# A change to a kernel

A Trainium2 kernel in Tile for eight cores. Each change is traced through the code before it is run; then its result is given, and at the end why.

## The inputs

From the reference program:

~~~python
D_MODEL = 1024
BATCH = 1
SEQ = 256
DEPTH = 1
DEC_BATCH = 1
DEC_SEQ = 256
PAST_LEN = 128
GRID_W = 64
NA_HEADS = 16
NA_HEAD_DIM = 64
NA_WIDTH = NA_HEADS * NA_HEAD_DIM
WIN_R = 8
WIN_C = 16
QCB = WIN_C
KCB = 2 * WIN_C
NCB = GRID_W // QCB
SSD_EXPAND = 2
D_INNER = SSD_EXPAND * D_MODEL
SSD_HEAD_DIM = 64
SSD_HEADS = D_INNER // SSD_HEAD_DIM
SSD_GROUPS = 8
SSD_STATE = 128
SSD_CONV = 5
SSD_CHUNK = 128
CONV_CH = D_INNER + 2 * SSD_GROUPS * SSD_STATE
MEM_TOKENS = 256
MEM_HEADS = 4
MEM_HEAD_DIM = 256
MEM_WIDTH = MEM_HEADS * MEM_HEAD_DIM
N_BRANCH = 3
D_FF = 2816
IN_SIZES = (NA_WIDTH, NA_WIDTH, NA_WIDTH, MEM_WIDTH, D_INNER, CONV_CH, 2 * SSD_HEADS, N_BRANCH * D_MODEL)
IN_WIDTH = 3 * NA_WIDTH + MEM_WIDTH + D_INNER + CONV_CH + 2 * SSD_HEADS + N_BRANCH * D_MODEL
RMS_EPS = 1e-6
NEG_INF = -1e30
kernel_name = 'hybrid_na_ssd_memory_encoder'
_first_inputs = setup_float32
_narrow_inputs = setup_float32
~~~

The reference program's inputs, by name, type and shape, before any split over the cores:

~~~text
x_prompt: bfloat16 [1, 256, 1024]
x_sample: bfloat16 [1, 256, 1024]
mem_prompt: bfloat16 [1, 256, 1024]
mem_sample: bfloat16 [1, 256, 1024]
ffn1_norm: bfloat16 [1, 1024]
ffn1_w_gate: bfloat16 [1, 1024, 2816]
ffn1_w_up: bfloat16 [1, 1024, 2816]
ffn1_w_down: bfloat16 [1, 2816, 1024]
mix_norm: bfloat16 [1, 1024]
w_in: bfloat16 [1, 1024, 13376]
na_q_norm: bfloat16 [1, 64]
na_k_norm: bfloat16 [1, 64]
na_rpb: bfloat16 [1, 16, 15, 31]
conv_w: bfloat16 [1, 5, 4096]
conv_b: bfloat16 [1, 4096]
dt_bias_f: bfloat16 [1, 32]
dt_bias_b: bfloat16 [1, 32]
a_log_f: bfloat16 [1, 32]
a_log_b: bfloat16 [1, 32]
ssd_d: bfloat16 [1, 32]
ssd_norm: bfloat16 [1, 2048]
mem_norm: bfloat16 [1, 1024]
w_mem_kv: bfloat16 [1, 1024, 2048]
mem_q_norm: bfloat16 [1, 256]
mem_k_norm: bfloat16 [1, 256]
w_br_na: bfloat16 [1, 1024, 1024]
w_br_ssd: bfloat16 [1, 2048, 1024]
w_br_mem: bfloat16 [1, 1024, 1024]
w_out: bfloat16 [1, 1024, 1024]
ffn2_norm: bfloat16 [1, 1024]
ffn2_w_gate: bfloat16 [1, 1024, 2816]
ffn2_w_up: bfloat16 [1, 1024, 2816]
ffn2_w_down: bfloat16 [1, 2816, 1024]
~~~

## The kernel

This version passes the check below. Parts that the changes do not touch are left out, as marked.

~~~python
import numpy as np
import concourse.bass as bass
import concourse.tile as tile
from concourse import mybir
BF = mybir.dt.bfloat16
F32 = mybir.dt.float32
F32R = mybir.dt.float32r
I32 = mybir.dt.int32
AF = mybir.ActivationFunctionType
ALU = mybir.AluOpType
AX = mybir.AxisListType
ALL = ("core_a", "core_b", "hbm")
G8 = [list(range(8))]
EPS = 1e-6
O_Q, O_K, O_V, O_QM, O_Z, O_XS, O_B, O_C, O_DT, O_G = (
    0, 1024, 2048, 3072, 4096, 6144, 8192, 9216, 10240, 10304)
MJ = (128, 128, 96)
def input_shard_spec():
    col = (None, None, ALL)
    return {
        "ffn1_w_gate": col, "ffn1_w_up": col, "ffn1_w_down": col,
        "ffn2_w_gate": col, "ffn2_w_up": col, "ffn2_w_down": col,
        "w_br_na": col, "w_br_ssd": col, "w_br_mem": col, "w_out": col,
        "mix_norm": (None, ALL), "ffn2_norm": (None, ALL), "ssd_norm": (None, ALL),
        "dt_bias_f": (None, ALL), "dt_bias_b": (None, ALL),
        "a_log_f": (None, ALL), "a_log_b": (None, ALL), "ssd_d": (None, ALL),
        "na_rpb": (None, ALL, None, None),
    }
def host_constants():
# ... lines 30 to 33 left out
    one = np.ones((128, 128), np.float32)
# ... lines 35 to 38 left out
    na = np.tile(na, (2, 4))
    flip = np.kron(np.eye(2), np.eye(64)[::-1]).astype(np.float32)
    return np.concatenate([ident, tri_f, one, tri_b, na, flip], 1).astype(mybir.dt.np(BF))
def kernel(tc: tile.TileContext, ins: dict, outs: list) -> None:
    nc = tc.nc
    V, S, PE, Q, GP = nc.vector, nc.scalar, nc.tensor, nc.sync, nc.gpsimd
# ... lines 45 to 49 left out
    with ExitStack() as es:
# ... lines 51 to 54 left out
        def W(shape, name, dt=BF):
            return wp.tile(shape, dt, name=name)
        def A(shape, name, dt=BF):
            return ap.tile(shape, dt, name=name)
        def T(s, shape, name, dt=BF, bufs=2, tag=None):
            tag = f"{tag or name}_{s}"
            return tp.tile(shape, dt, name=f"{name}_{s}", tag=tag, bufs=bufs)
        def K1(s, shape, name, dt=F32):
            return T(s, shape, name, dt, 4 if s < 2 else 2, "k1")
        def K2(s, shape, name, dt=F32):
            return T(s, shape, name, dt, 2, "k2")
        def KH(s, shape, name, dt=BF):
            return T(s, shape, name, dt, 4 if s < 2 else 2, "kh")
        def P(s, shape, name, dt=F32):
            return pm.tile(shape, dt, name=f"p_{name}{s}", tag=f"p{s}", bufs=3 if s < 2 else 2)
        with tc.block(name='main', schedule_with_timeline_sim=True):
            with ExitStack() as es2:
# ... lines 72 to 74 left out
                def after(d, other, why):
                    tc.add_manual_dep(d.ins, other.ins.name,
                                      mybir.DependencyInfo(mybir.DependencyClass.Sync, mybir.DependencyReason.DATA),
                                      reason=why)
                def ld(out, in_):
                    d = Q.dma_start(out=out, in_=in_)
                    if len(hist) >= 3:
                        after(d, hist[-3], "bounded load queue")
                    hist.append(d)
                    return d
                pending = []
                def later(out, in_):
                    pending.append((out, in_))
                def release(n, trigger=None):
                    for _ in range(min(n, len(pending))):
                        d = ld(*pending.pop(0))
                        if trigger is not None:
                            after(d, trigger, "exchange first")
                def bcast_row(row, n, parts=128):
                    return bass.AP(tensor=row.tensor, offset=row.offset, ap=[[0, parts], [1, n]])
# ... lines 95 to 99 left out
                def load_tok(src, s):
                    t = ap.tile([128, 2, 1024], BF, name=f"xt{s}", tag=f"xt{s}")
                    ld(t[:], src[0].rearrange("(a p) d -> p a d", p=128))
                    return t
                wg, wu, wd = [None, None], [None, None], [None, None]
                def bcast_row(row, n, parts=128):
                    return bass.AP(tensor=row.tensor, offset=row.offset, ap=[[0, parts], [1, n]])
# ... lines 107 to 111 left out
                def load_tok(src, s):
                    t = ap.tile([128, 2, 1024], BF, name=f"xt{s}", tag=f"xt{s}")
                    ld(t[:], src[0].rearrange("(a p) d -> p a d", p=128))
                    return t
                wg, wu, wd = [None, None], [None, None], [None, None]
                def load_gu(i, put=ld):
                    n = f"ffn{i + 1}_w_"
                    t = wp.tile([128, 6144], BF, name="wgu", tag="wgu")
                    wg[i] = t[:, 0:2816].rearrange("p (a f) -> p a f", a=8)
                    wu[i] = t[:, 2816:5632].rearrange("p (a f) -> p a f", a=8)
                    put(wg[i], ins[n + "gate"][0].rearrange("(a p) f -> p a f", p=128))
                    put(wu[i], ins[n + "up"][0].rearrange("(a p) f -> p a f", p=128))
                def load_d(i, put=ld):
                    wd[i] = wp.tile([128, 8, 3, 128], BF, name="wd", tag="wd")
                    w = ins[f"ffn{i + 1}_w_down"][0].rearrange("(r q) c -> q r c", r=8)
                    put(wd[i][:, :, 0:2, :], w[0:256].rearrange("(p j) r c -> p r j c", j=2))
                    put(wd[i][0:96, :, 2, :], w[256:352])
                xt = [None, None]
                xt[0] = load_tok(x_ins[0], 0)
                Q.dma_start(out=nrow[0:8, :], in_=ins["ffn1_norm"][0:1, :].rearrange("o (k c) -> (o k) c", k=8))
                Q.dma_start(out=idb[:], in_=consts[:, 0:128])
                rows = W([34, 128], "rows")
                D = GP
                D.dma_start(out=nrow[8:16, :], in_=ins["mem_norm"][0:1, :].rearrange("o (k c) -> (o k) c", k=8))
                cw = ins["conv_w"][0]
                D.dma_start(out=rows[0:10, :], in_=cw[:, bass.ds(pid * 256, 256)].rearrange("t (j c) -> t j c", j=2))
                D.dma_start(out=rows[10:15, :], in_=cw[:, bass.ds(pid * 128 + 2048, 128)])
                D.dma_start(out=rows[15:20, :], in_=cw[:, bass.ds(pid * 128 + 3072, 128)])
                cb = ins["conv_b"][0:1]
                D.dma_start(out=rows[20:22, :], in_=cb[:, bass.ds(pid * 256, 256)].rearrange("o (j c) -> (o j) c", j=2))
                D.dma_start(out=rows[22:23, :], in_=cb[:, bass.ds(pid * 128 + 2048, 128)])
                D.dma_start(out=rows[23:24, :], in_=cb[:, bass.ds(pid * 128 + 3072, 128)])
                D.dma_start(out=rows[24:25, :], in_=ins["mix_norm"][0:1, :])
                D.dma_start(out=rows[25:26, :], in_=ins["ffn2_norm"][0:1, :])
                D.dma_start(out=rows[26:28, :], in_=ins["ssd_norm"][0:1, :].rearrange("o (j c) -> (o j) c", j=2))
                for i, n in enumerate(("na_q_norm", "na_k_norm")):
                    gsrc = ins[n][0:1, :]
                    D.dma_start(out=rows[28 + i:29 + i, :].rearrange("o (e c) -> o e c", e=2),
                                in_=bass.AP(tensor=gsrc.tensor, offset=gsrc.offset, ap=[[64, 1], [0, 2], [1, 64]]))
                D.dma_start(out=rows[30:32, :], in_=ins["mem_q_norm"][0:1, :].rearrange("o (j c) -> (o j) c", j=2))
                D.dma_start(out=rows[32:34, :], in_=ins["mem_k_norm"][0:1, :].rearrange("o (j c) -> (o j) c", j=2))
                dtb = W([128, 8], "dtb")
                alg = W([128, 8], "alg")
                for i, d in enumerate("fb"):
                    D.dma_start(out=dtb[:, 4 * i:4 * i + 4], in_=bcast_row(ins[f"dt_bias_{d}"][0:1, :], 4))
                    D.dma_start(out=alg[:, 4 * i:4 * i + 4], in_=bcast_row(ins[f"a_log_{d}"][0:1, :], 4))
                Dcol = W([128, 2], "Dcol")
                dsrc = ins["ssd_d"][0:1, :]
                for e in range(2):
                    D.dma_start(out=Dcol[64 * e:64 * e + 64, :],
                                in_=bass.AP(tensor=dsrc.tensor, offset=dsrc.offset + e, ap=[[0, 64], [2, 2]]))
                load_gu(0)
                xt[1] = load_tok(x_ins[1], 1)
                load_d(0)
                cst = T(1, [128, 768], "cst", BF, 1, "zs")
                ld(cst[:], consts[:, 128:896])
                xo = T(0, [128, 4, 128], "xo", BF, 1, "s_x1")
                for s in range(2):
                    ld(xo[:, 2 * s:2 * s + 2, :],
                       x_ins[s][0][:, bass.ds(pid * 128, 128)].rearrange("(a p) d -> p a d", p=128))
                win = ins["w_in"][0].rearrange("(a p) f -> p a f", p=128)
                wtok = W([128, 8, 392], "wtok")
                wch = W([128, 8, 9 * 128], "wch")
                wqm = W([128, 8, 256], "wqm")
                wdt = T(0, [128, 8, 64], "wdt", BF, 1, "s_x0")
                later(wdt[:], win[:, :, O_DT:O_DT + 64])
                for i, o in enumerate((O_Q, O_K, O_V)):
                    later(wtok[:, :, i * 128:(i + 1) * 128], win[:, :, bass.ds(pid * 128 + o, 128)])
                later(wch[:, :, 512:640], win[:, :, bass.ds(pid * 128 + O_B, 128)])
                later(wch[:, :, 640:768], win[:, :, bass.ds(pid * 128 + O_C, 128)])
                later(wch[:, :, 256:512], win[:, :, bass.ds(pid * 256 + O_XS, 256)])
                rpbt = T(0, [64, 2, 448], "rpbt", BF, 1, "zs")
                rsrc = ins["na_rpb"][0]
                for h in range(2):
                    Q.dma_start(out=rpbt[:, h, :].rearrange("p (r c) -> p r c", r=7),
                                in_=bass.AP(tensor=rsrc.tensor, offset=rsrc.offset + h * 465 + 4 * 31 - 48,
                                            ap=[[1, 64], [31, 7], [1, 64]]))
                later(wch[:, :, 0:256], win[:, :, bass.ds(pid * 256 + O_Z, 256)])
                memt = wp.tile([128, 6144], BF, name="memt", tag="wgu")
                mt = memt[:, 0:4096].rearrange("p (s a d) -> p s a d", s=2, a=2)
                um = memt[:, 4096:6144].rearrange("p (k t) -> p k t", k=8)
                for s in range(2):
                    later(mt[:, s], m_ins[s][0].rearrange("(a p) d -> p a d", p=128))
                wkv = wp.tile([128, 8, 512], BF, name="wkv", tag="wkv")
                wkv_in = ins["w_mem_kv"][0].rearrange("(a p) f -> p a f", p=128)
                later(wkv[:, :, 0:256], wkv_in[:, :, bass.ds(head * 256, 256)])
                later(wkv[:, :, 256:512], wkv_in[:, :, bass.ds(head * 256 + 1024, 256)])
                later(wqm[:], win[:, :, bass.ds(head * 256 + O_QM, 256)])
                for b in range(3):
                    later(wch[:, :, (6 + b) * 128:(7 + b) * 128], win[:, :, bass.ds(pid * 128 + O_G + 1024 * b, 128)])
                onec = W([128, 1], "onec")
                V.memset(onec[:], 1.0)
                onef = W([128, 128], "onef", F32R)
                one32 = K1(1, [128, 128], "one32")
                V.memset(one32[:], 1.0)
                V.tensor_copy(onef[:], one32[:])
                with tc.high_priority():
                    warm = W([128, 512], "warm")
                    V.memset(warm[:], 0.0)
                    wps = P(1, [128, 512], "warm")
                    for _ in range(6):
                        PE.matmul(wps[:], warm[:, 0:128], warm[:], start=True, stop=True)
                gcol = W([128, 16], "gcol", F32)
                def gain_cols(i):
                    gps = P(0, [128, 16], "g", BF)
                    PE.transpose(gps[:, 0:8], nrow[0:8, :], idb[0:8, 0:8]) if i == 0 else \
                        PE.transpose(gps[:], nrow[:], idb[0:16, 0:16])
                    V.tensor_copy(gcol[:, 8 * i:8 * i + 8], gps[:, 8 * i:8 * i + 8])
                gain_cols(0)
                idf_ = W([128, 128], "idf", F32)
                V.tensor_copy(idf_[:], idb[:])
                idf = idf_[:]
                def rsqrt(s, v, n, tag):
                    y = T(s, [128, n], "rs_y" + tag, F32)
                    a = T(s, [128, n], "rs_a" + tag, F32)
                    yi = y[:].bitcast(I32)
                    V.tensor_scalar(yi, v.bitcast(I32), 1, None, op0=ALU.logical_shift_right)
                    V.tensor_scalar(yi, yi, -1, 1597463007, op0=ALU.mult, op1=ALU.add)
                    for _ in range(2):
                        V.scalar_tensor_tensor(a[:], y[:], -0.5, y[:], op0=ALU.mult, op1=ALU.mult)
                        V.tensor_tensor(a[:], a[:], v, op=ALU.mult)
                        V.scalar_tensor_tensor(y[:], a[:], 1.5, y[:], op0=ALU.add, op1=ALU.mult)
                    return y
                def bcast_tok(s, r, name):
                    dgt = K1(s, [128, 2, 128], "diag", F32R)
                    for t in range(2):
                        V.tensor_scalar(dgt[:, t, :], idf, r[:, t:t + 1], None, op0=ALU.mult)
                    ps = P(s, [128, 256], name)
                    PE.matmul(ps[:], onef[:], dgt[:].rearrange("p t c -> p (t c)"), start=True, stop=True)
                    return ps
                def row_scale(s, v, tag):
                    r = rsqrt(s, v, 2, tag)
                    ps = bcast_tok(s, r, "rb")
                    rB = T(s, [128, 256], "rB", F32, 1)
                    S.copy(rB[:], ps[:])
                    return r, rB
                def both(x):
                    return x.unsqueeze(1).to_broadcast([x.shape[0], 2, 256])
                def gain_transpose(s, src, g0, dst):
                    for q in range(4):
                        ps = P(s, [128, 2, 256], "xT", BF)
                        for c in range(2):
                            for t in range(2):
                                k = 2 * q + c
                                PE.transpose(ps[:, c, 128 * t:128 * t + 128], src(t)[:, 128 * k:128 * k + 128], idb[:])
                        S.mul(dst[:, 2 * q, :], ps[:, 0, :], gcol[:, g0 + 2 * q:g0 + 2 * q + 1])
                        vi = V.tensor_scalar(dst[:, 2 * q + 1, :], ps[:, 1, :], gcol[:, g0 + 2 * q + 1:g0 + 2 * q + 2], None,
                                             op0=ALU.mult)
                    return vi.ins
                def token_var(s, src):
                    ssq = T(s, [128, 2], "n_ssq", F32)
                    j0 = K2(s, [128, 1024], "sqa", BF)
                    S.activation(j0[:], src(0), AF.Square, accum_out=ssq[:, 0:1])
                    j1 = K2(s, [128, 1024], "sqb", BF)
                    V.tensor_tensor_reduce(out=j1[:], in0=src(1), in1=src(1), scale=1.0, scalar=0.0,
                                           op0=ALU.mult, op1=ALU.add, accum_out=ssq[:, 1:2])
                    v = T(s, [128, 2], "n_v", F32)
                    V.tensor_scalar(v[:], ssq[:], 1.0 / 1024, EPS, op0=ALU.mult, op1=ALU.add)
                    return v
                RA = [A([128, 6144], f"RA{s}") for s in range(2)]
                OMt = A([128, 4096], "OMt")
                RBt = A([128, 2, 2080], "RBt")
                RB = [RBt[:, s, :] for s in range(2)]
                H = [RA[s][:, 0:6144].rearrange("p (r j f) -> p r j f", r=8, j=3) for s in range(2)]
                ON = [RA[s][:, 0:2048].rearrange("p (r f) -> p r f", r=8) for s in range(2)]
                OS = [RA[s][:, 2048:6144].rearrange("p (r j f) -> p r j f", r=8, j=2) for s in range(2)]
                OM = OMt[:].rearrange("p (r j f) -> p r j f", r=8, j=2)
                XR = [RB[s].rearrange("p (r f) -> p r f", r=8) for s in range(2)]
                XD = RBt[:].rearrange("p s (r f) -> p s r f", r=8)
                XE = [A([128, 2048], f"XE{s}") for s in range(2)]
                MR = [XE[s][:].rearrange("p (r f) -> p r f", r=8) for s in range(2)]
                OUTB = [RB[s][:, 0:2048].rearrange("p (t r f) -> p t r f", r=8, t=2) for s in range(2)]
                shared = [t[:] for t in RA + [RBt, OMt] + XE]
                cc = es2.enter_context(tc.collective(replica_groups=G8, shared_outs=shared, sems=28))
                semi = iter(cc.sems)
                def bcast(dst, src, pat="R p f -> S p R f", loads=0):
                    sem = next(semi)
                    inc = cc.remote_dma_broadcast_einops(dst, src, remote_sem=sem, repeat=pat)
                    trigger = cc.last_trigger
                    cc.wait_inc(sem, inc, acquire=[dst])
                    release(loads, trigger)
                xres = [A([128, 256], f"xres{s}", F32) for s in range(2)]
                def split_scaled(hi, lo, src, g):
                    S.mul(hi, src, g)
                    V.scalar_tensor_tensor(lo, src, g, hi, op0=ALU.mult, op1=ALU.subtract)
                def residual(s):
                    ps = P(s, [128, 256], "xo", BF)
                    for t in range(2):
                        PE.transpose(ps[:, 128 * t:128 * t + 128], xo[:, 2 * s + t, :], idb[:])
                    S.copy(xres[s][:], ps[:])
                def ffn_up(i, s, X, rB, loads=(0, 0, 0), mid=None, midj=1):
                    hs = ap.tile([128, 3, 256], BF, name=f"hs{s}", tag=f"hs{s}")
                    for j in range(3):
                        m = MJ[j]
                        csl = slice(j, 256, 2) if j < 2 else slice(256, 352)
                        ps = P(s, [128, 2, 256], "up")
                        for q, w in enumerate((wg[i], wu[i])):
                            for k in range(8):
                                mi = PE.matmul(ps[0:m, q, :], w[:, k, csl], X[:, k, 0:256], start=k == 0, stop=k == 7)
                        if j == 0:
                            rB = rB()
                        gr = K2(s, [128, 2, 256], "f_gr")
                        V.tensor_tensor(gr[0:m, 0], ps[0:m, 0], rB[0:m], op=ALU.mult)
                        th = KH(s, [128, 256], "f_th")
                        ai = S.activation(th[0:m], gr[0:m, 0, :], AF.Tanh, scale=0.5)
                        V.tensor_tensor(gr[0:m, 1], ps[0:m, 1], rB[0:m], op=ALU.mult)
                        t2 = K1(s, [128, 256], "f_t2")
                        V.tensor_tensor(t2[0:m], gr[0:m, 0, :], gr[0:m, 1, :], op=ALU.mult)
                        vi = V.scalar_tensor_tensor(hs[0:m, j, :], th[0:m], 1.0, t2[0:m], op0=ALU.add, op1=ALU.mult)
                        bcast(H[s][0:m, :, j, :], hs[0:m, j, :], loads=loads[j])
                        if mid is not None and j == midj:
                            mid()
                        if j == 0:
                            first = mi.ins, ai.ins, vi.ins
                    return first, (mi.ins, ai.ins, vi.ins)
                def send_x(i, s, xf, g, loads=0):
                    xs_ = A([128, 260], f"xsend{i}{s}")
                    ai = S.mul(xs_[:, 0:256], xf[:], g)
                    sq = KH(s, [128, 256], "x_sq")
                    V.tensor_tensor(sq[:], xf[:], xf[:], op=ALU.mult)
                    ps = P(s, [128, 2], "xss")
                    for t in range(2):
                        PE.matmul(ps[:, t:t + 1], sq[:, 128 * t:128 * t + 128], onec[:], start=True, stop=True)
                    vi = V.tensor_copy(xs_[:, 256:260].bitcast(F32), ps[:])
                    bcast(XR[s].bitcast(I32), xs_[:].bitcast(I32), loads=loads)
                    return vi.ins, ai.ins
                def recv_norm(i, s):
                    X = XR[s]
                    v = T(s, [128, 2], "rn_v", F32)
                    V.tensor_reduce(v[:], X[:, :, 256:260].bitcast(F32).rearrange("p r t -> p t r"), op=ALU.add, axis=AX.X)
                    V.tensor_scalar(v[:], v[:], 1.0 / 1024, EPS, op0=ALU.mult, op1=ALU.add)
                    r, rB = row_scale(s, v[:], "x")
                    ev = evs[:, s, :]
                    if i == 0:
                        V.tensor_scalar(ev, v[:], EPS, None, op0=ALU.mult)
                    return X, r, rB, ev
                def ffn1_down(s):
                    ps = P(s, [128, 256], "dn")
                    n = 0
                    for j in range(3):
                        for r in range(8):
                            PE.matmul(ps[:], wd[0][0:MJ[j], r, j, :], H[s][0:MJ[j], r, j, :], start=n == 0, stop=n == 23)
                            n += 1
                    x1 = xres[s]
                    V.scalar_tensor_tensor(x1[:], ps[:], 0.25, xres[s][:], op0=ALU.mult, op1=ALU.add)
                    return x1
                evs = A([128, 2, 2], "evs", F32)
                kTm = A([128, 2, 2, 256], "kTm")
                vm = A([128, 2, 256], "vm")
                def mem_kv(s):
                    def src(t):
                        return mt[:, bass.ds(half, 1), t, :].rearrange("p o d -> p (o d)")
                    gain_transpose(s, src, 8, um)
                    v = token_var(s, src)
                    rm = rsqrt(s, v[:], 2, "n")
                    ev = T(s, [128, 2], "mk_ev", F32)
                    V.tensor_scalar(ev[:], v[:], EPS, None, op0=ALU.mult)
                    kn = K2(s, [128, 2, 256], "kn", F32)
                    ssq = T(s, [128, 2], "mk_s", F32)
                    pss = []
                    for t in range(2):
                        ps = P(s, [128, 512], "kv")
                        for k in range(8):
                            PE.matmul(ps[:], um[:, k, 128 * t:128 * t + 128], wkv[:, k, :], start=k == 0, stop=k == 7)
                        S.mul(vm[:, t, :], ps[:, 256:512], rm[:, t:t + 1])
                        junk = KH(s, [128, 256], "mk_j")
                        S.activation(junk[:], ps[:, 0:256], AF.Square, accum_out=ssq[:, t:t + 1])
                        pss.append(ps)
                    V.scalar_tensor_tensor(ssq[:], ssq[:], 1.0 / 256, ev[:], op0=ALU.mult, op1=ALU.add)
                    r = rsqrt(s, ssq[:], 2, "mk")
                    for t in range(2):
                        V.tensor_scalar(kn[:, t, :], pss[t][:, 0:256], r[:, t:t + 1], None, op0=ALU.mult)
                    pst = P(s, [128, 2, 256], "kT")
                    for t in range(2):
                        for j in range(2):
                            PE.transpose(pst[:, j, 128 * t:128 * t + 128], kn[:, t, 128 * j:128 * j + 128], idf)
                    for j in range(2):
                        split_scaled(kTm[:, j, 0, :], kTm[:, j, 1, :], pst[:, j, :], cols[:, 32 + j:33 + j])
                def load_branch():
                    wo = W([128, 8, 128], "wo")
                    wbr = wp.tile([128, 32, 128], BF, name="wkv", tag="wkv")
                    wbn, wbs = wbr[:, 0:8, :], wbr[:, 8:24, :]
                    wbm = wbr[:, 24:32, :].rearrange("p (h j) c -> p h j c", j=2)
                    later(wbn, ins["w_br_na"][0].rearrange("(k p) c -> p k c", p=128))
                    later(wbs, ins["w_br_ssd"][0].rearrange("(k p) c -> p k c", p=128))
                    later(wbm, ins["w_br_mem"][0].rearrange("(h p j) c -> p h j c", p=128, j=2))
                    later(wo[:], ins["w_out"][0].rearrange("(k p) c -> p k c", p=128))
                    return wo, wbn, wbs, wbm
                def mem_attn(s, loads):
                    ps = P(s, [128, 2, 256], "mq")
                    for t in range(2):
                        for k in range(8):
                            PE.matmul(ps[:, t, :],
                                      XD[:, bass.ds(half, 1), k, 128 * t:128 * t + 128].rearrange("p o c -> p (o c)"),
                                      wqm[:, k, :], start=k == 0, stop=k == 7)
                    ssq = T(s, [128, 2], "mk_s", F32)
                    for t in range(2):
                        junk = KH(s, [128, 256], "mk_j")
                        S.activation(junk[:], ps[:, t, :], AF.Square, accum_out=ssq[:, t:t + 1])
                    eh = evs[:, bass.ds(half, 1), :].rearrange("p o c -> p (o c)")
                    V.scalar_tensor_tensor(ssq[:], ssq[:], 1.0 / 256, eh, op0=ALU.mult, op1=ALU.add)
                    r = rsqrt(s, ssq[:], 2, "mk")
                    qn = K2(s, [128, 2, 256], "m_qn")
                    for t in range(2):
                        V.tensor_scalar(qn[:, t, :], ps[:, t, :], r[:, t:t + 1], None, op0=ALU.mult)
                    pst = P(s, [128, 2, 256], "mqT")
                    for j in range(2):
                        for t in range(2):
                            PE.transpose(pst[:, j, 128 * t:128 * t + 128], qn[:, t, 128 * j:128 * j + 128], idf)
                    qT = K2(s, [128, 2, 2, 256], "mq_T", BF)
                    for j in range(2):
                        split_scaled(qT[:, j, 0, :], qT[:, j, 1, :], pst[:, j, :], gsc[:, 3 + j:4 + j])
                    ss = P(s, [128, 2, 256], "ms")
                    mx = T(s, [128, 2], "m_mx", F32)
                    l = T(s, [128, 2], "m_l", F32)
                    p = K1(s, [128, 2, 256], "m_p", BF)
                    for t in range(2):
                        n = 0
                        for a, b in ((0, 0), (1, 0), (0, 1)):
                            for j in range(2):
                                PE.matmul(ss[:, t, :], qT[:, j, a, 128 * t:128 * t + 128], kTm[:, j, b, :],
                                          start=n == 0, stop=n == 5)
                                n += 1
                    V.tensor_reduce(mx[:], ss[:], op=ALU.max, axis=AX.X, negate=True)
                    for t in range(2):
                        S.activation(p[:, t, :], ss[:, t, :], AF.Exp, bias=mx[:, t:t + 1], accum_out=l[:, t:t + 1])
                    V.reciprocal(l[:], l[:])
                    for t in range(2):
                        V.tensor_scalar(p[:, t, :], p[:, t, :], l[:, t:t + 1], None, op0=ALU.mult)
                    ppt = P(s, [128, 2, 256], "mpT", BF)
# ... lines 442 to 453 left out
                def tok_proj(s, X, nrm):
# ... lines 455 to 459 left out
                    for t in range(2):
# ... lines 461 to 463 left out
                        if t == 0:
                            nrm = nrm()
                            _, rt, _, ev = nrm
                        V.scalar_tensor_tensor(dtx[:, t, :], ps[:, 384:392], rt[:, t:t + 1], dtbf[:], op0=ALU.mult, op1=ALU.add)
                        sq = K1(s, [128, 256], "qk_sq")
                        S.activation(sq[:], ps[:, 0:256], AF.Square)
                        S.mul(vt[:, t, :], ps[:, 256:384], rt[:, t:t + 1])
                        V.tensor_reduce(ssq[:, t, :], sq[:].rearrange("p (g c) -> p g c", g=4), op=ALU.add, axis=AX.X)
                        V.tensor_scalar(ssq[:, t, :], ssq[:, t, :], 1.0 / 64, ev[:, t:t + 1], op0=ALU.mult, op1=ALU.add)
                        pss.append(ps)
                    r = rsqrt(s, ssq[:].rearrange("p t g -> p (t g)"), 8, "qk")
# ... lines 475 to 486 left out
                def na_attn(s, qkT, vt, loads):
# ... lines 488 to 491 left out
                    for h in range(2):
# ... lines 493 to 498 left out
                        for qt in range(2):
                            i = 2 * h + qt
                            V.tensor_tensor_reduce(out=sc[:, qt, :], in0=ps[:, qt, :], in1=nab[:, i, :], scale=1.0,
                                                   scalar=-1e30, op0=ALU.add, op1=ALU.max, accum_out=mx[:, i:i + 1])
                        V.tensor_scalar(nm[:, 2 * h:2 * h + 2], mx[:, 2 * h:2 * h + 2], -1.0, None, op0=ALU.mult)
                        for qt in range(2):
# ... lines 505 to 526 left out
                def ch_proj(s, X, c, out):
                    for k in range(8):
                        PE.matmul(out, wch[:, k, 128 * c:128 * c + 128], X[:, k, 0:256], start=k == 0, stop=k == 7)
                def conv_in(s, X, rB):
                    xr = ap.tile([128, 4, 516], BF, name=f"xt{s}", tag=f"xt{s}")
# ... lines 532 to 534 left out
                    for c0 in (2, 0):
                        ps = P(s, [128, 2, 256], "cin")
                        for c in range(2):
                            ch_proj(s, X, 2 + c0 + c, ps[:, c, :])
                        V.tensor_tensor(raw[:, c0:c0 + 2, 2:258], ps[:], both(rB[:]), op=ALU.mult)
                        pc = P(s, [128, 2, 256], "conv")
                        for c in range(2):
# ... lines 542 to 544 left out
                        for c in range(2):
# ... lines 546 to 549 left out
                            S.activation(y[:], pc[:, c, :], AF.Identity, bias=bcol)
                            V.scalar_tensor_tensor(xc[:, c0 + c, :], th[:], 1.0, y[:], op0=ALU.add, op1=ALU.mult)
                    return xc
                def ssd_dt(s, dtx):
# ... lines 554 to 559 left out
                    V.scalar_tensor_tensor(y[:], z[:], -0.3069, z[:], op0=ALU.mult, op1=ALU.mult)
                    V.tensor_tensor(y[:], y[:], z[:], op=ALU.add)
                    V.tensor_scalar(w[:], z[:], 1.0, None, op0=ALU.add)
                    for _ in range(2):
                        S.activation(e[:], y[:], AF.Exp, scale=-1.0)
                        V.tensor_tensor(e[:], e[:], w[:], op=ALU.mult)
                        V.scalar_tensor_tensor(y[:], e[:], -1.0, y[:], op0=ALU.add, op1=ALU.add)
                    dt_ = T(s, [128, 2, 8], "s_dt", F32, 1)
                    V.scalar_tensor_tensor(dt_[:], dtx[:], 0.0, y[:], op0=ALU.max, op1=ALU.add)
                    dA = T(s, [128, 2, 8], "s_dA", F32, 1)
                    V.tensor_tensor(dA[:], dt_[:], nea[:].unsqueeze(1).to_broadcast([128, 2, 8]), op=ALU.mult)
# ... lines 571 to 573 left out
                def ssd_decay(s, dA, dAr):
                    E = [XE[s][:, 0:1536].rearrange("p (h c) -> p h c", h=4), T(s, [128, 4, 384], "s_E1", BF, 1)[:]]
# ... lines 576 to 600 left out
                    return E
                def z_gate(s, X, rB):
                    pz = P(2 * s, [128, 2, 256], "z")
                    for j in range(2):
                        ch_proj(s, X, j, pz[:, j, :])
                    gz = K2(s, [128, 2, 256], "gz")
                    V.tensor_tensor(gz[:], pz[:], both(rB[:]), op=ALU.mult)
                    th = T(s, [128, 2, 256], "z_th", BF, 1)
                    S.activation(th[:], gz[:], AF.Tanh, scale=0.5)
                    zs = T(s, [128, 2, 256], "zs", F32, 1)
                    V.scalar_tensor_tensor(zs[:], th[:], 1.0, gz[:], op0=ALU.add, op1=ALU.mult)
                    return zs
                def ssd_pre(s, xc, dt_):
# ... lines 614 to 620 left out
                    for d in range(2):
                        GP.tensor_tensor(xd[d][:].rearrange("p t (h c) -> p t h c", h=4),
                                        xk[:].rearrange("p t (h c) -> p t h c", h=4),
                                        dt_[:, :, 4 * d:4 * d + 4].unsqueeze(3).to_broadcast([128, 2, 4, 64]), op=ALU.mult)
# ... lines 625 to 630 left out
                    S.copy(cbs[:], pcb[:])
                    GP.tensor_tensor(cbF[:, 0:256], cbs[:, 0, :], mf[:, 0:256], op=ALU.mult)
                    GP.tensor_tensor(cbF[:, 256:384], cbs[:, 1, 128:256], mf[:, 256:384], op=ALU.mult)
                    GP.tensor_tensor(cbB[:, 0:128], cbs[:, 0, 0:128], mb[:, 0:128], op=ALU.mult)
                    GP.tensor_tensor(cbB[:, 128:384], cbs[:, 1, :], mb[:, 128:384], op=ALU.mult)
                    return xd, cbF, cbB
                def ssd(s, xc, pre, E, zs, loads):
# ... lines 638 to 640 left out
                    for j in range(2):
# ... lines 642 to 653 left out
                        yd = K1(s, [128, 256], "s_yd")
                        V.scalar_tensor_tensor(yd[:], xc[:, j, :], Dcf[:, j:j + 1], p[:], op0=ALU.mult, op1=ALU.add)
                        V.tensor_tensor(yz[:, j, :], yd[:], zs[:, j, :], op=ALU.mult)
                        S.activation(sq[:, j, :], yz[:, j, :], AF.Square)
# ... lines 658 to 661 left out
                    v = T(s, [128, 2], "s_v", F32)
                    V.tensor_scalar(v[:], pss[:], 0.25 / 256, EPS, op0=ALU.mult, op1=ALU.add)
                    r = rsqrt(s, v[:], 2, "s")
                    rb = bcast_tok(s, r, "sr")
# ... lines 666 to 669 left out
                def gates(s, X, rB):
                    gt = ap.tile([128, 3, 256], BF, name=f"gt{s}", tag=f"hs{s}")
                    for b in range(3):
                        ps = P(2 * s, [128, 256], "gt")
                        ch_proj(s, X, 6 + b, ps[:])
                        gg = K1(s, [128, 256], "gg")
                        V.tensor_tensor(gg[:], ps[:], rB[:], op=ALU.mult)
                        S.activation(gt[:, b, :], gg[:], AF.Tanh, scale=0.5)
                    return gt
                def merge(s, gt, x1):
                    wo, wbn, wbs, wbm = wbranch
                    pn = P(s, [128, 256], "bn")
                    for r in range(8):
                        PE.matmul(pn[:], wbn[:, r, :], ON[s][:, r, :], start=r == 0, stop=r == 7)
                    ta = K1(s, [128, 256], "g_a")
                    V.scalar_tensor_tensor(ta[:], gt[:, 0, :], 1.0, pn[:], op0=ALU.add, op1=ALU.mult)
                    def mem_term():
                        p = P(s, [128, 256], "bm")
                        n = 0
                        for h in range(4):
                            for j in range(2):
                                PE.matmul(p[:], wbm[:, h, j, :], OM[:, 2 * h + s, j, :], start=n == 0, stop=n == 7)
                                n += 1
                        return p, 2
                    def ssd_term():
                        p = P(s, [128, 256], "bs")
                        for k in range(16):
                            PE.matmul(p[:], wbs[:, k, :], OS[s][:, k // 2, k % 2, :], start=k == 0, stop=k == 15)
                        return p, 1
                    acc = ta
                    for i, term in enumerate((ssd_term, mem_term) if s == 0 else (mem_term, ssd_term)):
                        p, g = term()
                        tb = K1(s, [128, 256], f"g_t{i}")
                        V.scalar_tensor_tensor(tb[:], gt[:, g, :], 1.0, p[:], op0=ALU.add, op1=ALU.mult)
                        nxt = K1(s, [128, 256], f"g_s{i}") if i == 0 else A([128, 256], f"mg{s}")
                        V.tensor_tensor(nxt[:], acc[:], tb[:], op=ALU.add)
                        acc = nxt
                    bcast(MR[s], acc[:])
                def out_proj(s, x1):
                    wo = wbranch[0]
                    po = P(s, [128, 256], "wo")
                    for r in range(8):
                        PE.matmul(po[:], wo[:, r, :], MR[s][:, r, :], start=r == 0, stop=r == 7)
                    V.scalar_tensor_tensor(x1[:], po[:], 0.5, x1[:], op0=ALU.mult, op1=ALU.add)
                    return x1
                def x2_tok(s, x2):
                    ps = P(s, [128, 2, 128], "x2t")
                    for t in range(2):
                        PE.transpose(ps[:, t, :], x2[:, 128 * t:128 * t + 128], idf)
                    xk = A([128, 2, 128], f"x2t{s}", F32)
                    S.copy(xk[:], ps[:])
                    return xk
                def ffn2_down(s, x2t):
# ... lines 723 to 729 left out
                    for t in range(2):
                        V.scalar_tensor_tensor(ob[:, t, :], ps[t][:], 0.25, x2t[:, t, :], op0=ALU.mult, op1=ALU.add)
                        bcast(OUTB[s][:, t], ob[:, t, :])
                        Q.dma_start(out=outs[s][0][128 * t:128 * t + 128, :].rearrange("p (r c) -> p r c", r=8),
# ... lines 734 to 736 left out
                def down_a():
                    x1[0] = ffn1_down(0)
                    sx.append(send_x(0, 0, x1[0], gcs[0], loads=2))
                gcs = []
                release(1)
                for s in range(2):
# ... lines 743 to 746 left out
                    if s == 1:
                        with tc.issue_after(last[0]), tc.issue_after(xe):
                            residual(0)
                            cps = P(1, [128, 34], "cols", BF)
# ... lines 751 to 760 left out
                            gcs.append(gmix)
                    first, last = ffn_up(0, s, u0, lambda s=s, v=v: row_scale(s, v[:], "n")[1], loads=(1, 1, 2) if s == 0 else (1, 1, 1),
                                         mid=down_a if s else None)
                with tc.issue_after(first[0]), tc.issue_after(first[1]), tc.issue_after(first[2]):
                    gain_cols(1)
                    cum = W([128, 384], "cum", F32R)
                    S.copy(cum[:], cst[:, 0:384])
                    cumf, cumb = cum[:, 0:256], cum[:, 128:384]
                    strict = W([128, 2, 128], "strict", F32)
                    V.tensor_tensor(strict[:, 0, :], cst[:, 128:256], cst[:, 0:128], op=ALU.subtract)
                    V.tensor_tensor(strict[:, 1, :], cst[:, 128:256], cst[:, 256:384], op=ALU.subtract)
                    mf = W([128, 384], "mf")
                    mb = W([128, 384], "mb")
                    S.copy(mf[:, 0:256], cst[:, 0:256])
                    S.copy(mf[:, 256:384], cst[:, 0:128])
                    S.copy(mb[:, 0:128], cst[:, 256:384])
                    S.copy(mb[:, 128:384], cst[:, 128:384])
                    nab = W([128, 4, 256], "nab")
                    for h in range(2):
                        ps = P(h, [128, 2, 256], "nab")
                        for qt in range(2):
                            for r2 in range(2):
                                o = 64 * (3 - 2 * qt - r2)
                                PE.matmul(ps[64 * r2:64 * r2 + 64, qt, :], cst[0:64, 640:704], rpbt[:, h, o:o + 256],
                                          start=True, stop=True)
                        V.tensor_tensor(nab[:, 2 * h:2 * h + 2, :], ps[:],
                                        cst[:, 384:640].unsqueeze(1).to_broadcast([128, 2, 256]), op=ALU.add)
                with tc.issue_after(last[0]), tc.issue_after(sx[0][1]), tc.issue_after(sx[0][0]):
                    residual(1)
                    dg = W([128, 20, 128], "dg")
                    for ch in range(4):
                        for t in range(5):
                            col = (t * 2 + ch) if ch < 2 else (10 + 5 * (ch - 2) + t)
                            if ch < 2:
                                S.mul(dg[:, ch * 5 + t, :], idb[:], cwh[:, col:col + 1])
                            else:
                                V.tensor_scalar(dg[:, ch * 5 + t, :], idb[:], cwh[:, col:col + 1], None, op0=ALU.mult)
                    V.tensor_copy(wtok[:, :, 384:388], wdt[:, :, bass.ds(pid * 4, 4)])
                    V.tensor_copy(wtok[:, :, 388:392], wdt[:, :, bass.ds(pid * 4 + 32, 4)])
                    dtbf = W([128, 8], "dtbf", F32)
                    V.tensor_copy(dtbf[:], dtb[:])
                    nea = W([128, 8], "nea", F32)
                    S.activation(nea[:], alg[:], AF.Exp)
                    V.tensor_scalar(nea[:], nea[:], -1.0, None, op0=ALU.mult)
                    Dcf = W([128, 2], "Dcf", F32)
                    V.tensor_copy(Dcf[:], Dcol[:])
                x1[1] = ffn1_down(1)
                send_x(0, 1, x1[1], gmix, loads=2)
                release(4)
                wbranch = load_branch()
                st = [{}, {}]
                def conv_part(s):
                    st[s]["xc"] = conv_in(s, XR[s], st[s]["rB"])
                def tok_part(s):
                    d = st[s]
                    d["X"] = XR[s]
                    d["qkT"], d["vt"], d["dtx"], (_, _, d["rB"], _) = tok_proj(s, XR[s], lambda: recv_norm(0, s))
                def dt_part(s):
                    d = st[s]
                    d["dt"] = ssd_dt(s, d["dtx"])
                def decay_part(s):
                    d = st[s]
                    d["E"] = ssd_decay(s, *d["dt"][1:])
                def pre_part(s):
                    d = st[s]
                    d["pre"] = ssd_pre(s, d["xc"], d["dt"][0])
                def z_part(s):
                    st[s]["zs"] = z_gate(s, st[s]["X"], st[s]["rB"])
                def na_part(s, loads=0):
                    na_attn(s, st[s]["qkT"], st[s]["vt"], loads)
                def ssd_part(s, loads=0):
                    ssd(s, st[s]["xc"], st[s]["pre"], st[s]["E"], st[s]["zs"], loads)
                def gate_part(s):
                    st[s]["gt"] = gates(s, st[s]["X"], st[s]["rB"])
                def x2_part(s):
                    x2 = out_proj(s, x1[s])
                    send_x(1, s, x2, gf2)
                    st[s]["x2t"] = x2_tok(s, x2)
                tok_part(0)
                conv_part(0)
                dt_part(0)
                pre_part(0)
                decay_part(0)
                na_part(0, 4)
                tok_part(1)
                z_part(0)
                ssd_part(0, 0)
                mem_kv(2)
                load_gu(1, later)
                load_d(1, later)
                release(4)
                mem_attn(2, 0)
                conv_part(1)
                dt_part(1)
                pre_part(1)
                decay_part(1)
                na_part(1)
                z_part(1)
                gate_part(0)
                merge(0, st[0]["gt"], x1[0])
                ssd_part(1)
                x2_part(0)
                gate_part(1)
                merge(1, st[1]["gt"], x1[1])
                x2_part(1)
                ffn_up(1, 0, XR[0], lambda: recv_norm(1, 0)[2])
                ffn_up(1, 1, XR[1], lambda: recv_norm(1, 1)[2], mid=lambda: ffn2_down(0, st[0]["x2t"]), midj=1)
                ffn2_down(1, st[1]["x2t"])
~~~

## The check

Each version is built for the chip and then run in the instruction-level simulator with its race detector on. The run must end, and the outputs must be finite and agree with the reference within bounds. A version can fail by a data race, a semaphore race, a deadlock, NaN or inf, wrong values, a read of memory that it has not written, or a refusal by the build. The simulator fills memory that was never written with NaN and refuses most reads of bytes that still belong to an earlier tile. Tile gives a tile its slot at its first write; tiles of one tag take their slots in the order in which the code first writes them, while other ready work may be reordered; a deadlock over slots is found when the kernel is built.

## Change 1, to the kernel above

~~~diff
--- before.py
+++ after.py
@@ -223,14 +223,7 @@
                 idf = idf_[:]
                 def rsqrt(s, v, n, tag):
                     y = T(s, [128, n], "rs_y" + tag, F32)
-                    a = T(s, [128, n], "rs_a" + tag, F32)
-                    yi = y[:].bitcast(I32)
-                    V.tensor_scalar(yi, v.bitcast(I32), 1, None, op0=ALU.logical_shift_right)
-                    V.tensor_scalar(yi, yi, -1, 1597463007, op0=ALU.mult, op1=ALU.add)
-                    for _ in range(2):
-                        V.scalar_tensor_tensor(a[:], y[:], -0.5, y[:], op0=ALU.mult, op1=ALU.mult)
-                        V.tensor_tensor(a[:], a[:], v, op=ALU.mult)
-                        V.scalar_tensor_tensor(y[:], a[:], 1.5, y[:], op0=ALU.add, op1=ALU.mult)
+                    GP.tensor_scalar(y[:], v, -0.5, None, op0=ALU.pow)
                     return y
                 def bcast_tok(s, r, name):
                     dgt = K1(s, [128, 2, 128], "diag", F32R)
@@ -337,13 +330,14 @@
                     return vi.ins, ai.ins
                 def recv_norm(i, s):
                     X = XR[s]
-                    v = T(s, [128, 2], "rn_v", F32)
-                    V.tensor_reduce(v[:], X[:, :, 256:260].bitcast(F32).rearrange("p r t -> p t r"), op=ALU.add, axis=AX.X)
-                    V.tensor_scalar(v[:], v[:], 1.0 / 1024, EPS, op0=ALU.mult, op1=ALU.add)
-                    r, rB = row_scale(s, v[:], "x")
-                    ev = evs[:, s, :]
-                    if i == 0:
-                        V.tensor_scalar(ev, v[:], EPS, None, op0=ALU.mult)
+                    with tc.high_priority():
+                        v = T(s, [128, 2], "rn_v", F32)
+                        V.tensor_reduce(v[:], X[:, :, 256:260].bitcast(F32).rearrange("p r t -> p t r"), op=ALU.add, axis=AX.X)
+                        V.tensor_scalar(v[:], v[:], 1.0 / 1024, EPS, op0=ALU.mult, op1=ALU.add)
+                        r, rB = row_scale(s, v[:], "x")
+                        ev = evs[:, s, :]
+                        if i == 0:
+                            V.tensor_scalar(ev, v[:], EPS, None, op0=ALU.mult)
                     return X, r, rB, ev
                 def ffn1_down(s):
                     ps = P(s, [128, 256], "dn")
@@ -855,9 +849,9 @@
                 pre_part(1)
                 decay_part(1)
                 na_part(1)
-                z_part(1)
                 gate_part(0)
                 merge(0, st[0]["gt"], x1[0])
+                z_part(1)
                 ssd_part(1)
                 x2_part(0)
                 gate_part(1)
~~~

### Trace

1. The hunks in order.
- `rsqrt`: seven VectorE instructions and the tag `rs_a…` go. One `GP.tensor_scalar(y[:], v, -0.5, None, op0=ALU.pow)` now writes `rs_y…`, F32, `[128, n]`.
- `recv_norm`: the same lines are indented under `tc.high_priority()`. They touch `rn_v`, `rs_yx`, `diag` (k1), a PSUM tile of tag `p{s}`, `rB` and `evs`.
- Main sequence: `z_part(1)` moves from before `gate_part(0)` to after `merge(0, …)`. It touches tag `p2`, `k2_1`, `z_th_1`, `zs_1`, `XR[1]`, `rB` of stream 1, and columns 0..255 of `wch`.

2. Operand memories of the new GpSimd instruction. GpSimd cannot touch PSUM, as the Trainium skill states, so does any caller pass a PSUM `v`? `row_scale(s, v[:], "n")` and `recv_norm` pass F32 tiles from `T`, which is `tp.tile`. `mem_kv` passes `v[:]` (`n_v`) and `ssq[:]` (`mk_s`). `mem_attn` passes `ssq[:]`. `ssd` passes `s_v`, which a `V.tensor_scalar` has already moved out of `pss`. `tok_proj` passes `ssq[:].rearrange("p t g -> p (t g)")`; its allocation line is left out, but that `ssq` is the accumulating target of `V.tensor_reduce` and was bitcast as 4-byte data before. The other printed `T` tiles come from a pool separate from `pm`, the PSUM pool that `P` uses. The output `y` is also a `T` tile. No printed PSUM operand reaches GpSimd.

3. Shape and operator. For n = 2, input and output are both `[128, 2]`; for tag `qk`, 2 × 4 gives 8 columns against `[128, 8]`. The argument form (out, in, immediate, None, op0) is that of `V.tensor_scalar(nea[:], nea[:], -1.0, None, op0=ALU.mult)`. Does GpSimd take `pow`? The Trainium skill does not say. It does name GpSimd as running ordinary elementwise instructions, and `GP.tensor_tensor` stands in `ssd_pre`. No printed rule forbids the operator; a residual risk of refusal stays.

4. Values. The old code halved the bits, subtracted from 1597463007 and took two Newton steps: v^(-1/2). The new line raises v to -0.5, the same function. Could v be zero or negative, giving inf or NaN? `token_var` and `recv_norm` add `EPS` to a mean of squares. `mem_kv` adds `ev` = v·EPS, with v at least 1e-6, so at least 1e-12; the result is at most 1e6, finite. `tok_proj` adds `ev[:, t:t + 1]` and `mem_attn` adds `eh`, both from `evs`; `ssd` adds `EPS`. Every base is positive and every result finite. F32 in and F32 out raises no low-precision accumulation.

5. Waits that went with the removed block. The old chain ran on VectorE; consumers were `V.tensor_scalar(dgt…, r[:, t:t+1])`, `S.mul(vm…, rm…)` and similar. Now y comes from GpSimd, and VectorE and ScalarE must wait across engines. `y` and `v` are pool tiles accessed through ordinary operands, so Tile records read-after-write on `y`, and write-after-read on `v` when its slot is reused. For `rs_yx_0`, bufs = 2: `recv_norm(0,0)` and `recv_norm(1,0)` are the two users, so no third trip wraps. For `rs_ymk_2` there are two users, `mem_kv(2)` and `mem_attn(2)`. The pointer-scalar read is a tracked operand as well. Neighbouring Pool work (`xd`, `cbF`, `cbB` in `ssd_pre`) shares no bytes with `rs_y`. The VectorE/GpSimd port pair is a lock that delays one side; it does not change data.

6. Does the removal of `a` leave a dangling name? `a` was local to `rsqrt`; `return y` stays. `load_tok` and other printed uses have no `rs_a`. Space shrinks.

7. `recv_norm` under high priority. The names `r, rB, ev` are set inside a `with`, which opens no scope, so `return X, r, rB, ev` finds them. First trip: `recv_norm(0, 0)` comes from `nrm()` in `tok_proj` after the t = 0 projection. Can priority lift the reduce above the arrival of `XR[0]`? The write is `bcast(XR[s].bitcast(I32), …)` with `cc.wait_inc(sem, inc, acquire=[dst])`, and the reduce reads `X[:, :, 256:260]`, inside that dst. That dependency holds it. Middle trip, `recv_norm(0, 1)`: its PSUM tile has tag `p1`, and its diag tag `k1_1`; tiles of one tag keep code order in their first writes, so priority cannot make it overtake an earlier `p1` tile. Last trip, `recv_norm(1, 1)`: `rB_1` has one slot; its new first write waits for `gates(1)` and `conv_in` to be done with the old one.

8. Can the priority block close a slot cycle? In `ffn_up(1, 0, …)` `rB()` is called when one `up` tile is live in `p0` of three; the `rb` tile takes a second and is released by `S.copy(rB[:], ps[:])`. In `tok_proj`, first `ps`, then `rb`, then second `ps` make three of three, in unchanged code order. No tile is held across a wait on itself.

9. Moved `z_part(1)`. Tag `p2` users in code order: `mem_kv(2)`, `mem_attn(2)`, `z_part(1)` with `P(2 * s)` = `P(2)`, then `gate_part(1)`. `gate_part(0)` uses `P(0)` and `merge(0)` uses `P(0)` and `k1_0`, so neither enters `p2`, `k2_1` or `zs_1`. The order in every tag of `z_part(1)` is the old one. `zs_1` has one slot, earlier held by `cst`; its printed readers are in the earlier setup blocks. `st[1]["zs"]` is set before `ssd_part(1)` reads it.

10. Is `XR[1]` still intact at the new place? It is overwritten by `send_x(1, 1, …)` on any core, after `out_proj(1)` there, which needs `MR[1]` from all eight. Each `merge(1)` needs `OS[1]` from all, and each core's `ssd_part(1)` reads `zs`, produced from `XR[1]`. So the remote write follows this read. `MR[0]` lands in `XE[0]`, which `z_part(1)` does not touch. `z_part` has no `bcast`, so the order of `semi` is unchanged: attention of stream 1, `merge(0)`, `ssd_part(1)`. No semaphore count moves.

11. Left-out lines in `ssd`, `tok_proj` and `ssd_dt` hide further uses of these tiles, and are not guessed at.

12. Weighing. No data race, slot cycle or bad value follows from the printed lines. The riskiest new access is GpSimd's read of `v` and write of `y`; the pool tiles from `T`, tracked by Tile and held in SBUF, close it. The open point is `pow` on GpSimd. The forecast is a pass.

Verdict before the run: it passes the check (chance of passing: 86 in 100).

### Result

The version was refused by the build.

~~~text
AssertionError: tensor_scalar on nc.gpsimd: op0=pow and op1=bypass must each be one of bypass, add, subtract, mult, max, min, is_equal, is_gt, is_ge, is_le, is_lt, the Pool engine's TENSOR_SCALAR op set (neuron-cc: NCC_IXCG966 "Instruction engine check failed (Pool)"; a bit-vector op pair is a Vector-engine-only form there, NCC_IBIR766). not_equal and the bit-vector ops run on nc.vector.tensor_scalar; divide, pow, mod and abs_max on neither engine's tensor_scalar
~~~

## Trying a fix

The message names `tensor_scalar` on `nc.gpsimd` with op0=pow and op1=bypass. The only printed line with that pair is the new one in `rsqrt`, `GP.tensor_scalar(y[:], v, -0.5, None, op0=ALU.pow)`; its `None` and absent op1 give the bypass. `pow` is outside the Pool set, and the message adds that neither engine's `tensor_scalar` takes it, so changing the engine alone would not help. A repair must supply v^(-1/2) from allowed operators. The seed needs `logical_shift_right`, a bit-vector operator that the message sends to `nc.vector`, so the two seed instructions return there. The Newton steps need only mult and add and can stay on GpSimd, which keeps that arithmetic off VectorE. Every caller goes through `rsqrt`, so one place suffices; no other printed line uses `pow`.

~~~diff
--- before.py
+++ after.py
@@ -224,5 +224,13 @@
                 def rsqrt(s, v, n, tag):
                     y = T(s, [128, n], "rs_y" + tag, F32)
-                    GP.tensor_scalar(y[:], v, -0.5, None, op0=ALU.pow)
+                    a = T(s, [128, n], "rs_a" + tag, F32)
+                    yi = y[:].bitcast(I32)
+                    V.tensor_scalar(yi, v.bitcast(I32), 1, None, op0=ALU.logical_shift_right)
+                    V.tensor_scalar(yi, yi, -1, 1597463007, op0=ALU.mult, op1=ALU.add)
+                    for _ in range(2):
+                        GP.tensor_tensor(a[:], y[:], y[:], op=ALU.mult)
+                        GP.tensor_tensor(a[:], a[:], v, op=ALU.mult)
+                        GP.tensor_scalar(a[:], a[:], -0.5, 1.5, op0=ALU.mult, op1=ALU.add)
+                        GP.tensor_tensor(y[:], a[:], y[:], op=ALU.mult)
                     return y
                 def bcast_tok(s, r, name):
~~~

Every Pool operator is now mult or add, and the shift runs on VectorE as in the passing kernel. Moving the factor -0.5 behind the products is exact, so the values should match the old Newton steps. The `rs_a` tiles take back only the space they had before. Tile tracks the crossings between VectorE and GpSimd. The remaining risk is a fault that the refusal hid, from `tc.high_priority()` or the moved `z_part(1)`; the trace's slot and order arguments speak against one. Chance of passing: 84 in 100.

The patched version passed the check.

The run confirms the cause and the values of the patched `rsqrt`; it was not made on a chip. The patch cures the fault for the check. `tc.high_priority()`, the moved `z_part(1)` and the Newton steps on GpSimd stay. Given up is the single instruction: `rsqrt` now issues two on VectorE and eight on GpSimd. The run tested all hunks together, so it proves none of them alone.

## Why change 1 failed

The rule that decides the case comes from the message: the builder accepts a Pool `tensor_scalar` only when both of its operators belong to a fixed set for that instruction. The assertion concerns the instruction itself, so slots, waits and values do not enter. Before the change, `rsqrt` was protected because it used only a shift, mult and add, all on VectorE.

On a chip. The build refuses this version, so no program exists and nothing reaches a chip.

The trace in hindsight. Step 3 went wrong. It asked the right question about `pow`, then closed with "No printed rule forbids the operator" and treated that as near-permission. Its support, `GP.tensor_tensor` in `ssd_pre`, shows neither `tensor_scalar` nor `pow` on that engine. The printed code gave a warning: every printed `GP` compute call uses `ALU.mult`, no printed line of the kernel before the change uses `ALU.pow` on any engine, and the passing `rsqrt` spends eight instructions on a bit trick and Newton steps where one `pow` would do if it were accepted. Someone knowing Pool's operator set could decide it from the one line.

Step 1 also miscounts: the removed block issues two plus two times three, eight VectorE instructions, not the seven that step 1 states.

Step 12 named `pow` as the open point and still put the forecast on a pass. Steps 7 to 10, on the priority block and the moved `z_part(1)`, reached a result that the run bears out, as the patched version keeps both.

To carry over. When a change moves arithmetic to GpSimd or brings in an operator that the kernel uses nowhere else, check that operator against the engine's accepted set for that very instruction; a different instruction with `mult` on the same engine is no evidence.
